# A change to a kernel

A Trainium2 kernel in Tile. Each change is traced through the code before it is run; then its result is given, and at the end why.

## The inputs

From the reference program:

~~~python
D_MODEL = 1024
BATCH = 1
SEQ = 1024
DEPTH = 1
HEAD_DIM = 64
ATTN_GROUPS = ((128, 1), (512, 4), (2048, 16))
N_GROUPS = len(ATTN_GROUPS)
ATTN_HEADS_PER_GROUP = 4
ATTN_GROUP_WIDTH = ATTN_HEADS_PER_GROUP * HEAD_DIM
Q_BLOCK = 128
ROPE_THETA = 10000.0
RWKV_HEADS = 8
RWKV_WIDTH = RWKV_HEADS * HEAD_DIM
DECAY_LORA = 32
ICLR_LORA = 32
GATE_LORA = 96
RWKV_GN_EPS = 64e-5
D_FF = 4 * D_MODEL
PLE_DIM = 256
NORM_EPS = 1e-6
ATTN_QKV_COLS = 3 * N_GROUPS * ATTN_GROUP_WIDTH
RWKV_SPLITS = (RWKV_WIDTH, 2 * RWKV_WIDTH, 3 * RWKV_WIDTH,
               3 * RWKV_WIDTH + DECAY_LORA, 3 * RWKV_WIDTH + DECAY_LORA + ICLR_LORA)
RWKV_COLS = 3 * RWKV_WIDTH + DECAY_LORA + ICLR_LORA + GATE_LORA
GATE_COLS = 2 * D_MODEL
IN_COLS = ATTN_QKV_COLS + RWKV_COLS + GATE_COLS
kernel_name = 'hybrid_dilated_attn_rwkv7_gated_block'
~~~

The reference program's inputs, by name, type and shape:

~~~text
x: float32 [1, 1024, 1024]
p: float32 [1, 1, 1024, 256]
mix_pre_norm: float32 [1, 1024]
w_in: float32 [1, 1024, 6048]
rwkv_mu: float32 [1, 1696]
rwkv_w0: float32 [1, 512]
rwkv_w2: float32 [1, 32, 512]
rwkv_a0: float32 [1, 512]
rwkv_a2: float32 [1, 32, 512]
rwkv_g2: float32 [1, 96, 512]
rwkv_k_k: float32 [1, 512]
rwkv_k_a: float32 [1, 512]
rwkv_r_k: float32 [1, 8, 64]
rwkv_ln_w: float32 [1, 512]
rwkv_ln_b: float32 [1, 512]
w_attn_up: float32 [1, 256, 1024]
w_rwkv_up: float32 [1, 512, 1024]
w_out: float32 [1, 1024, 1024]
mix_post_norm: float32 [1, 1024]
ffn_pre_norm: float32 [1, 1024]
w_ff_in: float32 [1, 1024, 4096]
w_ff_out: float32 [1, 4096, 1024]
ffn_post_norm: float32 [1, 1024]
w_ple: float32 [1, 256, 1024]
w_ple_gate: float32 [1, 1024, 1024]
ple_post_norm: float32 [1, 1024]
~~~

## The kernel

This version passes the check below. Parts that the changes do not touch are left out, as marked.

~~~python
import math
from contextlib import ExitStack
import numpy as np
import concourse.bass as bass
import concourse.tile as tile
from concourse import mybir
from concourse._compat import with_exitstack
F32 = mybir.dt.float32
F32R = mybir.dt.float32r
AF = mybir.ActivationFunctionType
OP = mybir.AluOpType
AX = mybir.AxisListType
PSUM = bass.MemoryType.PSUM
DRAM = bass.MemoryType.DRAM
D = 1024
T = 1024
KT = D // 128
HD = 64
DILS = (1, 4, 16)
CH = 64
NCH = T // CH
RW = 512
NU = RW // 128
FF = 4096
EPS = 1e-6
GN_EPS = 64e-5
DECAY = math.exp(-0.5)
SCALE = HD ** -0.5
NEG = -1e30
MM = 0.2135
TABLE = {AF.Exp: 0, AF.Sqrt: 1, AF.Sigmoid: 2, AF.Tanh: 2}
C_ID, C_MASK, C_BLK, C_RST, C_EPS, C_GN = 0, 128, 256, 384, 448, 449
N_CS0 = 450
C_BAND, C_BD, C_SEL = N_CS0, N_CS0 + 256, N_CS0 + 384
N_CST = C_SEL + 768
P_MUR, P_MUK, P_MUV, P_MUX, P_W0, P_A0, P_KK, P_KA, P_RK, P_LW, P_LB = (
    0, 4, 8, 12, 14, 18, 22, 26, 30, 34, 38)
N_PRM = 42
class Engine:
    def __init__(self, eng, order, fixed, per):
        self.eng, self.order, self.fixed, self.per = eng, order, fixed, per
        self.end, self.table = 0.0, None
    def __getattr__(self, name):
        f = getattr(self.eng, name)
        def call(*a, **kw):
            n = max(math.prod(x.shape[1:]) for x in a if hasattr(x, "shape"))
            o = self.order
            us = self.fixed + n * self.per
            if name == "activation" and a[2] in TABLE and self.table != TABLE[a[2]]:
                us += 1.3
                self.table = TABLE[a[2]]
            self.end = max(self.end, o.t) + us
            o.dep = max(self.end, o.dep + us, o.t + 0.2 + us)
            return f(*a, **kw)
        return call
class Order:
    def __init__(self):
        self.t = self.dep = 0.0
        self.chains = []
        self.dense = []
        self.cur = self.nxt = None
        self.busy = {}
    def spawn(self, gen, prio=1, after=0.0):
        self.chains.append([self.t + after, prio, gen])
        self.chains.sort(key=lambda c: c[1])
    def add(self, body, load=None, gate=None, late=False):
        self.dense.append((gate, load, body, late))
    def pick(self):
        for i, (gate, load, body, late) in enumerate(self.dense):
            if gate() if gate else i == 0:
                del self.dense[i]
                return body(*load()) if load else body(), late
        return None
    def ahead(self):
        if self.nxt is None:
            self.nxt = self.pick()
    def fill(self):
        if self.cur is None:
            self.cur, self.nxt = self.nxt or self.pick(), None
            if self.cur is None:
                return False
            if not self.cur[1]:
                self.ahead()
        try:
            self.dep = self.t
            d = next(self.cur[0])
        except StopIteration:
            self.cur = None
            return self.fill()
        self.t += d
        self.dep = self.t
        return d > 0
    def run(self):
        while self.chains or self.cur or self.dense or self.nxt:
            for c in self.chains:
                if c[0] <= self.t:
                    try:
                        self.dep = self.t
                        d = next(c[2])
                        c[0] = self.dep + 0.2 if d is None else self.t + d
                    except StopIteration:
                        self.chains.remove(c)
                    break
            else:
                if not self.fill():
                    self.t = max(self.t + 0.1, min((c[0] for c in self.chains), default=0.0))
                    assert self.t < 1e4
    def until(self, t):
        return max(t - self.t, 0.0) + 0.3
    def free(self, *tags):
        while any(self.busy.get(g, 0.0) > self.t for g in tags):
            yield max(min(self.busy.get(g, 0.0) for g in tags) - self.t, 0.05)
    def first(self, tags):
        return min(tags, key=lambda g: self.busy.get(g, 0.0))
    def hold(self, tag):
        self.busy[tag] = self.dep + 0.2
@with_exitstack
def layer(ctx: ExitStack, tc: tile.TileContext, x, pT, wz, wup, w_out, wff1, w_ff2, w_ple, w_pleg,
          lora, prm, gains, cst, rope, out):
    nc = tc.nc
    PE, SY = nc.tensor, nc.sync
    sch = Order()
    V = Engine(nc.vector, sch, 0.07, 0.00104)
    S = Engine(nc.scalar, sch, 0.18, 0.0007)
    G = Engine(nc.gpsimd, sch, 0.08, 0.0022)
    ctx.enter_context(tc.manual_schedule(engines={mybir.EngineType.PE}))
    const = ctx.enter_context(tc.tile_pool(name="const", bufs=1))
    small = ctx.enter_context(tc.tile_pool(name="small", bufs=4))
    wpool = ctx.enter_context(tc.tile_pool(name="w", bufs=2))
    dram = ctx.enter_context(tc.tile_pool(name="dram", bufs=1, space=DRAM))
    o_scr = [dram.tile([128, T], F32, name=f"oscr{w}") for w in range(NU)]
    g_scr = [dram.tile([128, T], F32, name=f"gscr{j}") for j in range(16)]
    h_scr = [dram.tile([128, D], F32, name=f"hscr{i}") for i in range(8)]
    sa_scr = [dram.tile([128, T], F32, name=f"sascr{w}") for w in range(2 * NU)]
    bv_scr = [dram.tile([128, T], F32, name=f"bvscr{w}") for w in range(NU)]
    og_scr = [dram.tile([128, T], F32, name=f"ogscr{w}") for w in range(NU)]
    done = set()
    def mm(out_, a, b, us, start=True, stop=True):
        PE.matmul(out_, a, b, start=start, stop=stop)
        sch.t += us
        sch.dep = sch.t
    def tr(out_, a, us, idn=None):
        PE.transpose(out_, a, ident if idn is None else idn)
        sch.t += us
        sch.dep = sch.t
    def mm3(ps, pairs):
        n = len(pairs)
        for i, (ah, al, bh, bl) in enumerate(pairs):
            PE.matmul(ps, ah, bh, start=i == 0, stop=False)
            yield MM
            PE.matmul(ps, ah, bl, start=False, stop=False)
            yield MM
            PE.matmul(ps, al, bh, start=False, stop=i == n - 1)
            yield MM
    def now(gen):
        for us in gen:
            sch.t += us
            sch.dep = sch.t
    def wait(cond):
        while not cond():
            yield 0.3
    def chain_bank(shape, name, tags=("m0", "m1")):
        tag = sch.first(tags)
        yield from sch.free(tag)
        return psum.tile(shape, F32, name=name, tag=tag), tag
    def wload(src, n=1024):
        raw = wpool.tile([128, 1024], F32, name="wr")
        SY.dma_start(raw[:, :n], src)
        hi = wpool.tile([128, 1024], F32R, name="wh")
        S.activation(hi[:, :n], raw[:, :n], AF.Copy)
        lo = wpool.tile([128, 1024], F32R, name="wl")
        G.tensor_tensor(lo[:, :n], raw[:, :n], hi[:, :n], OP.subtract)
        return hi, lo
    def rstd_of(ss, name):
        r = small.tile([128, 1], F32, name=name)
        S.activation(r, ss, AF.Sqrt, bias=eps, scale=1.0 / D)
        V.reciprocal(r, r)
        return r
    psum = ctx.enter_context(tc.tile_pool(name="ps", bufs=1, space=PSUM))
    ust = ExitStack()
    upool = ust.enter_context(tc.tile_pool(name="u", bufs=1, side="right"))
    uT = [[upool.tile([128, KT, 512], F32R, name=f"u{p}{h}") for h in range(2)] for p in "hl"]
    def zbank():
        return psum.tile([128, 512], F32, name="z", tag="z", bufs=3)
    def zhalf(ps, hi, lo, h):
        yield from mm3(ps, [(hi[:, k * 128:k * 128 + 128], lo[:, k * 128:k * 128 + 128],
                             uT[0][h][:, k, :], uT[1][h][:, k, :]) for k in range(KT)])
    edges = const.tile([128, 2], F32, name="edges")
    zl = [[], []]
    with tc.tile_pool(name="xin", bufs=1) as xp:
        xts = [xp.tile([128, D], F32, name=f"xt{i}") for i in range(8)]
        def load_x(*tiles):
            for i in tiles:
                SY.dma_start(xts[i], x[i * 128:(i + 1) * 128, :])
        g1 = xp.tile([1, D], F32, name="g1")
        SY.dma_start(g1, gains[0:1, :])
        load_x(0)
        cs = const.tile([128, N_CS0], F32, name="cs")
        SY.dma_start(cs, cst[:, 0:N_CS0])
        ident = cs[:, C_ID:C_ID + 128]
        eps = cs[:, C_EPS:C_EPS + 1]
        load_x(1)
        one = xp.tile([1, 128], F32, name="one")
        V.memset(one, 1.0)
        warm = xp.tile([1, 128], F32, name="warm")
        S.activation(warm, one, AF.Sqrt)
        g0 = xp.tile([128, D], F32, name="g0")
        for b, c in enumerate((slice(0, 512), slice(512, 1024))):
            ps = psum.tile([128, 512], F32, name="gb", tag=f"s{b + 2}")
            mm(ps, one, g1[:, c], 0.86)
            S.activation(g0[:, c], ps, AF.Copy)
        tp = [0]
        ub = {}
        def stats(i):
            ss = small.tile([128, 1], F32, name="ss")
            us = xp.tile([128, D], F32, name="us", bufs=4)
            S.activation(us, xts[i], AF.Square, accum_out=ss)
            ub[i] = us, rstd_of(ss, "rs")
        def u_tile(i):
            h, ts = i // 4, slice((i % 4) * 128, (i % 4) * 128 + 128)
            us, r = ub[i]
            V.scalar_tensor_tensor(us, xts[i], r, g0, op0=OP.mult, op1=OP.mult)
            for b in range(2):
                ps = psum.tile([128, 4, 128], F32, name="tp", tag=("m0", "m1", "s1", "s2")[tp[0] % 4])
                tp[0] += 1
                for k in range(4):
                    tr(ps[:, k, :], us[:, (4 * b + k) * 128:(4 * b + k + 1) * 128], 0.11)
                o = (slice(None), slice(4 * b, 4 * b + 4), ts)
                S.activation(uT[0][h][o], ps, AF.Copy)
                V.tensor_tensor(uT[1][h][o], ps, uT[0][h][o], OP.subtract)
        def z_quarter(n, q):
            h, ts = q // 2, slice((q % 2) * 256, (q % 2) * 256 + 256)
            if q % 2 == 0:
                zl[h].append(psum.tile([128, 512], F32, name="z", tag="s3") if h and n else zbank())
            hi, lo = wl[n]
            now(mm3(zl[h][n][:, ts], [(hi[:, k * 128:k * 128 + 128], lo[:, k * 128:k * 128 + 128],
                                       uT[0][h][:, k, ts], uT[1][h][:, k, ts]) for k in range(KT)]))
        stats(0)
        stats(1)
        u_tile(0)
        wl = [wload(wz[0])]
        load_x(2)
        u_tile(1)
        stats(2)
        wl.append(wload(wz[1]))
        load_x(3, 4, 5, 6, 7)
        pr = const.tile([128, N_PRM], F32, name="pr")
        SY.dma_start(pr, prm)
        omu = const.tile([128, 14], F32, name="omu")
        V.tensor_scalar(omu, pr[:, 0:14], -1.0, 1.0, op0=OP.mult, op1=OP.add)
        oka = const.tile([128, NU], F32, name="oka")
        V.tensor_scalar(oka, pr[:, P_KA:P_KA + NU], -1.0, 1.0, op0=OP.mult, op1=OP.add)
        for q in range(4):
            for n in range(2):
                i = 2 * q + 2 + n
                z_quarter(n, q)
                if i < 7:
                    stats(i + 1)
                if i < 8:
                    u_tile(i)
    rt = ctx.enter_context(tc.tile_pool(name="rt", bufs=1, reuse_waits="tile"))
    TAGN = {"BT": 2048, "TM0": 4096, "TM1": 4096, "AR0": 2048, "AR1": 2048, "BK": 2048, "UV": 2048,
            "v": 1024, "r": 1024, "k": 1024, "Ep": 1024, "En": 1024, "a": 1024, "kk": 1024,
            "px": 1024, "pg": 512, "ex": 512, "py": 512, "gst": 512}
    BUFS = {"gst": 2}
    def rtile(shape, name, tag, dt=F32):
        n = 1
        for d in shape[1:]:
            n *= d
        assert n <= TAGN[tag], (shape, tag)
        return rt.tile(shape, dt, name=name, tag=tag, bufs=BUFS.get(tag, 1))
    def shift_half(dst, ps, h, mu, om, edge):
        lo, hi = h * 512, h * 512 + 512
        S.activation(dst[:, lo:hi], ps, AF.Copy, scale=om)
        if h == 0:
            V.tensor_copy(edge, ps[:, 511:512])
        else:
            V.scalar_tensor_tensor(dst[:, lo:lo + 1], edge, mu, dst[:, lo:lo + 1], op0=OP.mult, op1=OP.add)
        V.scalar_tensor_tensor(dst[:, lo + 1:hi], ps[:, 0:511], mu, dst[:, lo + 1:hi],
                               op0=OP.mult, op1=OP.add)
    def add_z(wi, evac, gate=None):
        def body(hi, lo):
            for h in range(2):
                ps = zbank()
                yield from zhalf(ps, hi, lo, h)
                evac(h, ps)
        sch.add(body, lambda: wload(wz[wi]), gate)
    def add_gate(j):
        def evac(h, ps):
            st = rtile([128, 512], "gst", "gst")
            S.activation(st, ps, AF.Copy)
            SY.dma_start(g_scr[j][:, h * 512:(h + 1) * 512], st)
        add_z(32 + j, evac, lambda: True)
    wst = rtile([128, RW], "wst", "py")
    SY.dma_start(wst, lora[0:128])
    wsh = rtile([128, RW], "wsh", "ex", F32R)
    V.tensor_copy(wsh, wst)
    V.tensor_tensor(wsh[64:96], wst[64:96], wsh[64:96], OP.subtract)
    a2l = rtile([128, RW], "a2l", "pg", F32R)
    V.tensor_tensor(a2l[96:128], wst[96:128], wsh[96:128], OP.subtract)
    g2 = rtile([128, RW], "g2", "BK")
    g2r = rtile([128, 2, RW], "g2r", "UV", F32R)
    SY.dma_start(g2[0:96], lora[128:224])
    V.tensor_copy(g2r[0:96, 0], g2[0:96])
    V.tensor_tensor(g2r[0:96, 1], g2[0:96], g2r[0:96, 0], OP.subtract)
    xw = rtile([128, T], "xw", "px")
    xg = rtile([128, T], "xg", "Ep")
    for h in range(2):
        for n, t in ((0, xw), (1, xg)):
            ps = zl[h][n]
            c = slice(P_MUX + n, P_MUX + n + 1)
            shift_half(t, ps, h, pr[:, c], omu[:, c], edges[:, n:n + 1])
    xwh = rtile([128, T], "xwh", "AR1", F32R)
    xgr = rtile([128, 2, T], "xgr", "BT", F32R)
    xgh, xgl = xgr[:, 0], xgr[:, 1]
    lst = rtile([128, 8, 512], "lst", "TM1")
    def lora_out():
        S.activation(xw[0:96], xw[0:96], AF.Tanh)
        S.activation(xwh, xw, AF.Copy)
        V.tensor_tensor(xwh[32:64], xw[32:64], xwh[32:64], OP.subtract)
        S.activation(xg[0:96], xg[0:96], AF.Sigmoid)
        S.activation(xgh, xg, AF.Copy)
        V.tensor_tensor(xgl[0:96], xg[0:96], xgh[0:96], OP.subtract)
        V.tensor_tensor(xgh[96:128], xg[96:128], xgh[96:128], OP.subtract)
        yield 8.0
        i = 0
        for w in range(NU):
            sl = slice(w * 128, w * 128 + 128)
            for n in range(3):
                dst = (sa_scr[2 * w], sa_scr[2 * w + 1], og_scr[w])[n]
                for h in range(2):
                    hs = slice(h * 512, h * 512 + 512)
                    ps, tag = yield from chain_bank([128, 512], "lo", ("m0", "m1", "s1", "s2", "s3"))
                    if n == 0:
                        mm(ps, wsh[0:96, sl], xwh[0:96, hs], MM)
                    elif n == 1:
                        mm(ps, wsh[96:128, sl], xwh[96:128, hs], MM, stop=False)
                        mm(ps, wsh[96:128, sl], xgh[96:128, hs], MM, start=False, stop=False)
                        mm(ps, a2l[96:128, sl], xwh[96:128, hs], MM, start=False)
                    else:
                        now(mm3(ps, [(g2r[0:96, 0, sl], g2r[0:96, 1, sl], xgh[0:96, hs], xgl[0:96, hs])]))
                    st = lst[:, i % 8]
                    i += 1
                    if n < 2:
                        bc = (P_W0, P_A0)[n] + w
                        S.activation(st, ps, AF.Sigmoid, bias=pr[:, bc:bc + 1])
                    else:
                        S.activation(st, ps, AF.Copy)
                    sch.hold(tag)
                    SY.dma_start(dst[:, hs], st)
                    if w:
                        yield 1.0
            done.add(("lo", w))
    RKV = {}
    def add_rkv(w):
        RKV[w] = {}
        for n, nm, pc in ((0, "r", P_MUR), (1, "k", P_MUK), (2, "v", P_MUV)):
            def evac(h, ps, nm=nm, pc=pc):
                d = RKV[w]
                if h == 0:
                    d["x" + nm] = rtile([128, T], nm, nm)
                    d["e" + nm] = small.tile([128, 1], F32, name="edge")
                shift_half(d["x" + nm], ps, h, pr[:, pc + w:pc + w + 1], omu[:, pc + w:pc + w + 1],
                           d["e" + nm])
                if h:
                    d[nm] = d["x" + nm]
            add_z(2 + 3 * w + n, evac, lambda nm=nm: w == 0 or (nm, w - 1) in done)
    blk = cs[:, C_BLK:C_BLK + 128]
    mask = cs[:, C_MASK:C_MASK + 128]
    rst = cs[:, C_RST:C_RST + 64]
    def head_sums(src, hs):
        ps, tag = yield from chain_bank([128, 512], "hs")
        mm(ps, blk, src[:, hs], 0.86)
        return ps, tag
    halves = (slice(0, 512), slice(512, 1024))
    SB3 = [const.tile([128, 128], F32, name=f"S{i}") for i in range(2)]
    for t in SB3:
        V.memset(t, 0.0)
    c3 = lambda t: t.rearrange("p (c t) -> p c t", c=NCH)
    U = {}
    def elementwise(w):
        yield from wait(lambda: ("lo", w) in done)
        pc = lambda c: pr[:, c + w:c + w + 1]
        En = rtile([128, T], "En", "En")
        Ep = rtile([128, T], "Ep", "Ep")
        a = rtile([128, T], "a", "a")
        SY.dma_start(En, sa_scr[2 * w])
        SY.dma_start(a, sa_scr[2 * w + 1])
        yield from wait(lambda: "r" in RKV[w] and "k" in RKV[w])
        r, k = RKV[w]["r"], RKV[w]["k"]
        AR = rtile([128, NCH, 128], "AR", f"AR{w % 2}")
        BK = rtile([128, NCH, 128], "BK", "BK")
        kk = rtile([128, T], "kk", "kk")
        S.activation(kk, k, AF.Square, scale=pc(P_KK))
        d0 = sch.dep
        S.activation(BK[:, :, 64:128], c3(a), AF.Identity, scale=pc(P_KA), bias=oka[:, w:w + 1])
        for c in range(NCH):
            V.tensor_tensor_scan(Ep[:, c * 64:c * 64 + 64], rst, En[:, c * 64:c * 64 + 64], 0.0,
                                 op0=OP.mult, op1=OP.add)
        d1 = sch.dep
        yield sch.until(d0)
        ps, tag = yield from chain_bank([128, 512], "hs")
        for i in range(8):
            mm(ps[:, 2 * i:2 * i + 2], kk[:, i * 128:(i + 1) * 128], cs[:, C_BLK:C_BLK + 128:64], 0.215)
        rn = small.tile([128, 16], F32, name="rn", bufs=1)
        V.tensor_scalar(rn, ps[:, 0:16], 1e-24, None, op0=OP.max)
        sch.hold(tag)
        S.activation(rn, rn, AF.Sqrt)
        V.reciprocal(rn, rn)
        for b in range(2):
            S.activation(kk[:, halves[b]].rearrange("p (a c) -> p a c", c=64),
                         rn[:, 8 * b:8 * b + 8, None].to_broadcast([128, 8, 64]), AF.Copy)
        d0 = sch.dep
        V.tensor_tensor(BK[:, :, 64:128], BK[:, :, 64:128], c3(k), OP.mult)
        sch.dep = max(d1, S.end)
        S.activation(En, Ep, AF.Exp, scale=DECAY)
        S.activation(Ep, Ep, AF.Exp, scale=-DECAY)
        d1 = sch.dep
        wc = small.tile([128, NCH], F32, name="wc", bufs=2)
        V.tensor_copy(wc, Ep[:, 63::64])
        G.tensor_tensor(BK[:, :, 0:64], c3(a), c3(En), OP.mult)
        G.tensor_tensor(AR[:, :, 64:128], c3(r), c3(Ep), OP.mult)
        d2 = sch.dep
        yield sch.until(d0)
        for hs in halves:
            ps, tag = yield from chain_bank([128, 512], "bc")
            for i in range(4):
                tr(ps[:, i * 128:(i + 1) * 128], kk[:, hs][:, i * 128:(i + 1) * 128], 0.11)
            V.scalar_tensor_tensor(kk[:, hs], k[:, hs], pc(P_KK), ps, op0=OP.mult, op1=OP.mult)
            sch.hold(tag)
        done.add(("k", w))
        sch.dep = max(sch.dep, d1)
        V.scalar_tensor_tensor(AR[:, :, 1:64], c3(kk)[:, :, 1:64], -1.0, c3(Ep)[:, :, 0:63],
                               op0=OP.mult, op1=OP.mult)
        V.tensor_scalar(AR[:, :, 0], kk[:, 0::64], -1.0, None, op0=OP.mult)
        V.tensor_tensor(BK[:, :, 64:128], BK[:, :, 64:128], c3(En), OP.mult)
        yield None
        V.tensor_tensor(BK[:, :, 0:64], BK[:, :, 0:64], c3(kk), OP.mult)
        TM = rtile([128, 2, NCH, 128], "TM", f"TM{w % 2}")
        yield sch.until(max(sch.dep, d2))
        for g in range(4):
            cg = slice(4 * g, 4 * g + 4)
            for h in range(2):
                hp = slice(64 * h, 64 * h + 64)
                yield from sch.free(f"m{h}")
                ps = psum.tile([128, 4, 128], F32, name="A", tag=f"m{h}")
                for c in range(4):
                    mm(ps[:, c, :], BK[hp, 4 * g + c, :], AR[hp, 4 * g + c, :], 0.215)
                V.tensor_tensor(TM[:, h, cg, :], ps, mask[:, None, :].to_broadcast([128, 4, 128]), OP.mult)
                sch.hold(f"m{h}")
# ... lines 451 to 455 left out
    def bonus(w, r):
        yield from wait(lambda: "v" in RKV[w])
        v = RKV[w]["v"]
        pss = []
        for hs in halves:
            ps, tag = yield from head_sums(r, hs)
            V.tensor_tensor(r[:, hs], ps, v[:, hs], OP.mult)
            sch.hold(tag)
        SY.dma_start(bv_scr[w], r)
        done.add(("r", w))
    def invert(w):
        TA = U[w]["TM"][:, :, :, 0:64].rearrange("p h c t -> p (h c) t")
        Mp = rtile([64, 32, 32], "Mp", "a")
        X = rtile([64, 32, 32], "X", "kk")
# ... lines 470 to 484 left out
        TQ = rtile([64, 32, 32], "TQ", "Ep")
# ... lines 486 to 491 left out
        for b in range(2):
            ps, tag = yield from chain_bank([128, 16, 32], "tq")
            for i in range(16):
                p = 16 * b + i
                mm(ps[32:64, i, :], TA[0:32, p, 32:64], TQ[0:32, p, :], 0.09)
            V.tensor_copy(TQ[32:64, 16 * b:16 * b + 16, :], ps[32:64])
            sch.hold(tag)
        yield None
        for b in range(2):
            ps, tag = yield from chain_bank([128, 16, 32], "tr")
            for i in range(16):
                p = 16 * b + i
                mm(ps[0:32, i, :], TQ[32:64, p, :], TA[32:64, p, 32:64], 0.09)
            V.tensor_copy(TA[0:32, 16 * b:16 * b + 16, 32:64], ps[0:32])
            sch.hold(tag)
        done.add(("T", w))
    def before_scan(w):
# ... lines 509 to 511 left out
        UV = d["UV"] = rtile([128, NCH, 128], "UV", "UV")
        BT = d["BT"] = rtile([128, NCH, 128], "BT", "BT")
# ... lines 514 to 529 left out
    def scan(w):
# ... lines 531 to 535 left out
        for c in range(NCH):
            if c % 4 == 0:
                tag = ("s1", "s3")[(c // 4) % 2]
                yield from sch.free(tag)
                zy = psum.tile([128, 4, 128], F32, name="zy", tag=tag)
            q = zy[:, c % 4, :]
            if c:
                mm(q, AR[:, c, :], St, 0.215, stop=False)
            for h in range(2):
                hv = slice(64 * h, 64 * h + 64)
                mm(q[0:64, hv], TM[64:128, h, c, 0:64], UV[64:128, c, hv], 0.107, start=c == 0 and h == 0,
                   stop=h == 1)
            zs = small.tile([64, 128], F32, name="zs", bufs=2)
            V.tensor_copy(zs, q[0:64])
            d0 = sch.dep
            if 0 < c < NCH - 1:
                sw = small.tile([128, 128], F32, name="sw", bufs=1)
                S.activation(sw, St, AF.Copy, scale=wc[:, c:c + 1])
            yield sch.until(d0)
            u = psum.tile([64, 128], F32, name="uu", tag="s2")
            for h in range(2):
                hv = slice(64 * h, 64 * h + 64)
                mm(u[:, hv], TM[0:64, h, c, 0:64], zs[:, hv], 0.107)
            V.tensor_copy(UV[0:64, c, :], u)
            yield None
            if c < NCH - 1:
                s3 = psum.tile([128, 64], F32, name="s3", tag="s2")
                for h in range(2):
                    hp = slice(64 * h, 64 * h + 64)
                    mm(s3[hp, :], BT[:, c, hp], UV[:, c, hp], 0.107)
            for h in range(2):
                hv = slice(64 * h, 64 * h + 64)
                mm(q[64:128, hv], TM[:, h, c, 64:128], UV[:, c, hv], 0.107, start=c == 0 and h == 0,
                   stop=h == 1)
            if c < NCH - 1:
# ... lines 571 to 585 left out
    def post(w, i, zy, yq):
# ... lines 587 to 593 left out
        mc = small.tile([128, 8], F32, name="mc", bufs=2)
# ... lines 595 to 603 left out
        vc = small.tile([128, 8], F32, name="vc", bufs=2)
# ... lines 605 to 610 left out
        ps, tag = yield from chain_bank([128, 4, 64], "yt")
# ... lines 612 to 620 left out
    def prepare(w):
        yield from elementwise(w)
        yield from invert(w)
    def rwkv():
        yield from prepare(0)
        for w in range(NU):
            yield from wait(lambda: ("T", w) in done)
            yield from before_scan(w)
            if w + 1 < NU:
                sch.spawn(prepare(w + 1), 1)
            yield from scan(w)
    GORD = (2, 1, 0)
    A = {}
    rope_t, MD, NAT = {}, {}, {}
    def attn_ok(n, x):
        if n == 0:
            return ("S", NU - 2) in done and ("T", NU - 1) in done and (x < 2 or ("v", NU - 1) in done)
        if n == 1:
            return ("T", NU - 1) in done and attn_ok(0, x) and (x < 2 or ("vk", 0) in done)
        return ("B", n - 2) in done and (x < 2 or ("vk", n - 1) in done)
    def add_attn(n):
# ... lines 642 to 644 left out
        L = T // d
        base = 14 + (g * 2 + hp) * 3
        A[n] = {}
        def permuted(dst, ps, h):
            S.activation(dst.rearrange("p (r i) -> p i r", r=d)[:, h * (L // 2):(h + 1) * (L // 2), :],
                         ps.rearrange("p (i r) -> p i r", r=d), AF.Copy)
# ... lines 651 to 668 left out
        def v_evac(h, ps):
            if h == 0:
                A[n]["vx"] = rtile([128, T], "v", "v")
            permuted(A[n]["vx"], ps, h)
            if h == 1:
                A[n][2] = A[n]["vx"]
                A[n]["t"] = sch.dep
# ... lines 676 to 678 left out
    def attention():
# ... lines 680 to 683 left out
        def stat(n=4):
            c = col[0]
            col[0] += 8 * n
            return st[:, c:c + 8 * n].rearrange("p (a b) -> p a b", b=n)
        OTA = rtile([128, 2, 2, T], "OTA", "TM0")
        OTB = rtile([128, 2, 2, T], "OTB", "TM1")
        OT = {g: (OTA[:, 0], OTA[:, 1], OTB[:, 0])[i] for i, g in enumerate(GORD)}
        SB = rtile([128, 4, 2, 256], "SB", "BK")
        PB = rtile([128, 4, 4, 128], "PB", "UV")
        vkb = rtile([128, 2, 8, 128], "vkb", "BT")
        def turn(n):
            yield from wait(lambda: 2 in A[n])
            yield sch.until(A[n]["t"])
            for b in range(2):
                ps, tag = yield from chain_bank([128, 4, 128], "av", ("s1", "s2"))
                for i in range(4):
                    tr(ps[:, i, :], A[n][2][:, (4 * b + i) * 128:(4 * b + i + 1) * 128], 0.107)
                S.activation(vkb[:, n % 2, 4 * b:4 * b + 4, :], ps, AF.Copy)
                sch.hold(tag)
            done.add(("vk", n))
# ... lines 704 to 718 left out
    def unit(n, g, hp, o, vk, SB, PB, amask):
        d = DILS[g]
        L = T // d
        q, k = A[n][0], A[n][1]
        band, bdm = amask[:, 0:256], amask[:, 256:384]
        B = {}
        def scores(b0):
            yield from sch.free("m0", "m1")
            sps = [psum.tile([128, 2, 256], F32, name="sc", tag=f"m{h}") for h in range(2)]
            for b in (b0, b0 + 1):
# ... lines 729 to 731 left out
                for h in range(2):
                    hs = slice(64 * h, 64 * h + 64)
                    mm(sps[h][:, b % 2, :w_], q[hs, b * 128:(b + 1) * 128], k[hs, k0:k0 + w_], w_ / 600)
                B[b] = (first, w_, k0)
            for b in (b0, b0 + 1):
# ... lines 737 to 744 left out
                nm = small.tile([128, 2], F32, name="nm")
# ... lines 746 to 751 left out
        for b0 in range(0, 8, 2):
            if b0 < 6:
                yield from scores(b0 + 2)
            for b in (b0, b0 + 1):
# ... lines 756 to 759 left out
                tp = psum.tile([128, 4, 128], F32, name="pt", tag=tag)
# ... lines 761 to 763 left out
                P = PB[:, b % 4]
# ... lines 765 to 770 left out
            for b in (b0, b0 + 1):
                P, nk, k0, t1 = B[b]
                yield sch.until(t1)
                if b % 4 == 0:
                    yield from sch.free("s3")
                    po = psum.tile([128, 4, 128], F32, name="po", tag="s3")
                for h in range(2):
                    hs = slice(64 * h, 64 * h + 64)
                    for j in range(nk):
                        mm(po[hs, b % 4, :], vk[:, k0 // 128 + j, hs], P[:, 2 * h + j, :], 0.215,
                           start=j == 0, stop=j == nk - 1)
            if b % 4 == 3:
# ... lines 783 to 807 left out
        ps, tag = yield from chain_bank([128, 64], "rc")
# ... lines 809 to 814 left out
    def combine(OT, OA, stat):
# ... lines 816 to 851 left out
        for b in range(2):
            hs = halves[b]
            for hp in range(2):
                o = OA[:, hp, hs]
                for g in (2, 1, 0):
                    ps, tag = yield from chain_bank([128, 512], "cb", ("m0", "m1", "s3"))
                    mm(ps, sel[0:64, 2 * g + hp, :], row[:, hs], MM)
                    x_ = OT[g][:, hp, hs]
                    if g == 2:
# ... lines 861 to 871 left out
    E_RN = 3.5
    SC_Z, SC_U, SC_S = 0.6, 0.6, 0.9
    AT_E, AT_P = 2.6, 0.9
# ... lines 875 to 885 left out
    def mgpool():
        if not mg_:
            ust.close()
            mg_["p"] = ctx.enter_context(tc.tile_pool(name="mg", bufs=1, side="right", reuse_waits="tile"))
        return mg_["p"]
    def mtile(p, h, shape, name, dt):
        return mgpool().tile(shape, dt, name=name, tag=f"mt{p}{h}")
# ... lines 893 to 895 left out
    def bank(tags=("s1", "s2", "s3")):
        zi[0] += 1
        return psum.tile([128, 512], F32, name="bk", tag=tags[zi[0] % len(tags)])
    def load_or(w, eng):
        raw = wpool.tile([128, 1024], F32, name="wr")
        SY.dma_start(raw, o_scr[w])
        hl = rtile([128, 2, T], "orw", ("AR0", "AR1", "BK", "UV")[w], F32R)
        S.activation(hl[:, 0], raw, AF.Copy)
        eng.tensor_tensor(hl[:, 1], raw, hl[:, 0], OP.subtract)
        orT[w] = (hl[:, 0], hl[:, 1])
    def merge(j):
        def load():
            hi, lo = wload(wup[j], 768)
            if j % 2 == 0:
                gt = [rtile([128, T], "g", t) for t in ("a", "kk")]
            else:
                gt2 = rtile([128, 2, T], "g", "BT")
                gt = [gt2[:, 0], gt2[:, 1]]
            for n in range(2):
                SY.dma_start(gt[n], g_scr[2 * j + n])
                S.activation(gt[n], gt[n], AF.Sigmoid)
            return hi, lo, gt
        def body(hi, lo, gt):
# ... lines 919 to 925 left out
            for h, hs in enumerate(halves):
                ps = bank(("s1", "s2"))
                yield from mm3(ps, [wk[2 + i] + (orT[i][0][:, hs], orT[i][1][:, hs]) for i in range(NU)])
                V.tensor_tensor(gr[:, hs], gr[:, hs], ps, OP.mult)
            for h, hs in enumerate(halves):
                while ("A", h) not in done or sch.t < OA_t[h]:
                    yield 0.0
                if mT[0][h] is None:
                    for p in range(2):
                        mT[p][h] = mtile("hl"[p], h, [128, KT, 512], f"mt{p}{h}", F32R)
                ps = zbank()
                yield from mm3(ps, [wk[i] + (oh[:, hs], ol[:, hs]) for i, (oh, ol) in enumerate(oaT)])
                V.tensor_tensor(ga[:, hs], ga[:, hs], ps, OP.mult)
# ... lines 939 to 946 left out
    GA, GB = ("TM0", "TM1"), ("AR0", "AR1", "BK", "UV")
    GC = ("BT", "r", "k", "Ep", "En", "a", "kk")
    def pieces(tags, name, dt):
        out_ = []
        for tag in tags:
            n = TAGN[tag] // 1024
            t = rtile([128, n, 1024], name, tag, dt)
            out_ += [t[:, i] for i in range(n)]
        return out_
    class Split:
        def __init__(self, pcs):
            self.p = [k2(t) for t in pcs]
        def __getitem__(self, key):
            _, k, t = key
            return self.p[k // 2][:, k % 2, t]
    def wsplit(raw_src, outs, shape=None, eng=G):
        raw = wpool.tile([128, 1024], F32, name="wr")
        raw = k2(raw) if shape else raw
        SY.dma_start(raw, raw_src)
        for hi, lo, sl in outs:
            S.activation(hi, raw if sl is None else raw[:, sl], AF.Copy)
            eng.tensor_tensor(lo, raw if sl is None else raw[:, sl], hi, OP.subtract)
    def wo_half(c, tags):
        pcs = pieces(tags, f"wo{c}", F32R)
        res = []
        for i in range(4):
            hi, lo = k2(pcs[i]), k2(pcs[4 + i])
            wsplit(w_out[256 * i:256 * i + 256, halves[c]].rearrange("(k p) c -> p k c", p=128),
                   [(hi, lo, None)], 2, V)
            res += [(hi[:, k, :], lo[:, k, :]) for k in range(2)]
        return res
    def tok(i):
        return i // 4, slice((i % 4) * 128, (i % 4) * 128 + 128)
    wo = {}
    y0 = {}
    ss0 = const.tile([128, 8], F32, name="ss0")
    def out_0(i):
        def body():
            h, ts = tok(i)
            if i == 1:
                wo[1] = wo_half(1, GB)
            ps = zbank()
            yield from mm3(ps, [(mT[0][h][:, k, ts], mT[1][h][:, k, ts]) + wo[0][k] for k in range(KT)])
            if i % 2 == 0:
                y0[i // 2] = rtile([128, 2, 512], "y0", ("r", "k", "Ep", "En")[i // 2])
            y = y0[i // 2][:, i % 2]
            V.tensor_copy(y, ps)
            jk = rtile([128, 512], "jk", "gst")
            S.activation(jk, y, AF.Square, accum_out=ss0[:, i:i + 1])
        sch.add(body)
    def out_1(i):
        def body():
            h, ts = tok(i)
            if i == 0:
# ... lines 1001 to 1006 left out
                fT[0][0], fT[1][0] = Split(pc[0:4]), Split(pc[4:8])
            ps = zbank()
            SY.dma_start(gn["x"][i % 2], x[i * 128:(i + 1) * 128, :])
            yield from mm3(ps, [(mT[0][h][:, k, ts], mT[1][h][:, k, ts]) + wo[1][k] for k in range(KT)])
# ... lines 1011 to 1014 left out
    def ss2(srcs, jks):
        sc = small.tile([128, 2], F32, name="sc")
        for c in range(2):
            S.activation(jks[c], srcs[c], AF.Square, accum_out=sc[:, c:c + 1])
        ss = small.tile([128, 1], F32, name="ss")
        V.tensor_tensor(ss, sc[:, 0:1], sc[:, 1:2], OP.add)
        return rstd_of(ss, "rs")
# ... lines 1022 to 1038 left out
    def mixed(i, ps):
# ... lines 1040 to 1046 left out
        ss = small.tile([128, 1], F32, name="ss")
# ... lines 1048 to 1064 left out
    NG = FF // 512
    def ff1_half(ps, hi, lo, h):
        return mm3(ps, [(hi[:, k * 128:(k + 1) * 128], lo[:, k * 128:(k + 1) * 128],
                         fT[0][h][:, k, slice(0, 512)], fT[1][h][:, k, slice(0, 512)]) for k in range(KT)])
    def ff1_evac(ps, j, h):
        if not h1:
            for p in range(2):
                h1.append(mtile("hl"[p], 1, [128, 4, 2, 512], f"h1{p}", F32R))
        f1 = rtile([128, 512], "f1", "gst")
        f2 = rtile([128, 512], "f2", ("ex", "py")[h])
        S.activation(f1, ps, AF.Relu)
        V.tensor_tensor(f2, f1, f1, OP.mult)
        S.activation(h1[0][:, j, h, :], f2, AF.Copy)
        V.tensor_tensor(h1[1][:, j, h, :], f2, h1[0][:, j, h, :], OP.subtract)
    def load_w2(g, k):
        if not w2:
            w2.extend(pieces(GB, "w2", F32R))
        r0 = (4 * g + k) * 128
        wsplit(w_ff2[r0:r0 + 128, :], [(w2[k], w2[4 + k], full)])
    def ff1(g, j):
        def body(hi, lo):
            for h in range(2):
                ps = zbank()
                yield from ff1_half(ps, hi, lo, h)
                ff1_evac(ps, j, h)
            load_w2(g, j)
        sch.add(body, lambda: wload(wff1[4 * g + j]))
    def ff1_first():
        def body(w_a, w_b):
            for h in range(2):
                while sch.t < t_f.get(4 * h + 3, 1e9):
                    yield 0.0
                for j, w in enumerate((w_a, w_b)):
                    if h and j:
                        sch.ahead()
                    ps = zbank()
                    yield from ff1_half(ps, *w, h)
                    ff1_evac(ps, j, h)
            for j in range(2):
                load_w2(0, j)
# ... lines 1105 to 1123 left out
    P = {}
    def last_weights():
        pg = pieces(GA, "wpg", F32R)
        P["wpg"] = [[Split(pg[4 * p:4 * p + 4]), mtile("hl"[p], 0, [128, KT, 512], "wpg", F32R)]
                    for p in range(2)]
        wpg = P["wpg"]
        for k in range(KT):
            wsplit(w_pleg[k * 128:(k + 1) * 128, :],
                   [(wpg[0][c][:, k, slice(0, 512)], wpg[1][c][:, k, slice(0, 512)], halves[c])
                    for c in range(2)])
        P["g3"] = rtile([128, D], "g3", "v")
        SY.dma_start(P["g3"], gains[3:4, :].to_broadcast([128, D]))
    def ple_weights():
        pq = pieces(GB, "pq", F32R)
        P["p"], P["w"] = (pq[0:2], pq[2:4]), (pq[4:6], pq[6:8])
        P["sg"] = mtile("h", 1, [128, 4, D], "sgr", F32)
        P["jk"] = mtile("l", 1, [128, 4, D], "jkr", F32)
        P["g4"] = P["jk"][:, 0]
        SY.dma_start(P["g4"], gains[4:5, :].to_broadcast([128, D]))
        for k in range(2):
            wsplit(pT[k * 128:(k + 1) * 128, :], [(P["p"][0][k], P["p"][1][k], full)])
            wsplit(w_ple[k * 128:(k + 1) * 128, :], [(P["w"][0][k], P["w"][1][k], full)])
    hT = {}
    def finish(i):
# ... lines 1148 to 1156 left out
        hi = wpool.tile([128, KT, 128], F32R, name="wh")
        lo = wpool.tile([128, KT, 128], F32R, name="wl")
        yield from put_T(a, hi, lo, 0)
        hT[i] = (hi, lo, sch.dep + 0.1)
    def gate_mm(i):
        def body():
            if i == 0:
                ple_weights()
            hi, lo, t0 = hT[i]
            wpg = P["wpg"]
            for c in range(2):
                ps = zbank()
                yield from mm3(ps, [(hi[:, k, :], lo[:, k, :], wpg[0][c][:, k, slice(0, 512)],
                                     wpg[1][c][:, k, slice(0, 512)]) for k in range(KT)])
                S.activation(P["sg"][:, i % 4, halves[c]], ps, AF.Sigmoid)
            done.add(("G", i))
        sch.add(body, None, lambda: i in hT and sch.t >= hT[i][2])
    def e_mm(i):
        def body():
            ts = slice(i * 128, i * 128 + 128)
            sg = P["sg"][:, i % 4]
            sc = small.tile([128, 2], F32, name="sc")
# ... lines 1179 to 1185 left out
            ss = small.tile([128, 1], F32, name="ss")
# ... lines 1187 to 1194 left out
    M_LAT, P_LAT = 7.5, 6.0
# ... lines 1196 to 1212 left out
_INS = ["x", "pT", "wz", "wup", "w_out", "wff1", "w_ff2", "w_ple", "w_pleg", "lora", "prm", "gains",
        "cst", "rope"]
def _constants():
# ... lines 1216 to 1238 left out
    for g, d in enumerate(DILS):
        order = np.arange(T).reshape(T // d, d).T.reshape(-1)
        rope[g, 0] = np.tile(cos[:, order], (4, 1))
        rope[g, 1] = np.tile(np.concatenate([-sin[:, order], sin[:, order]]), (2, 1))
    return c, rope
def _tiles(w, cols):
    k, n = w.shape[0] // 128, w.shape[1] // 128
    return np.ascontiguousarray(w.reshape(k, 128, n, 128).transpose(2, 1, 0, 3).reshape(n, 128, k * 128))
def _layout(inp):
    g = {k: np.asarray(v) for k, v in inp.items()}
    w = g["w_in"][0]
    A, R = 3 * 768, 1696
    wa, wr, wg = w[:, :A], w[:, A:A + R], w[:, A + R:]
# ... lines 1252 to 1290 left out
def kernel(**inputs):
# ... lines 1292 to 1297 left out
    for name in _INS:
        a = np.ascontiguousarray(lay[name])
        arrays[f"in_{name}_dram"] = a
        args.append(nc.dram_tensor(f"in_{name}_dram", a.shape, mybir.dt.from_np(a.dtype),
                                   kind="ExternalInput").ap())
    args.append(nc.dram_tensor("out_0_dram", (T, D), F32, kind="ExternalOutput").ap())
# ... lines 1304 to 1308 left out
~~~

## The check

Each version is built for the chip and then run in the instruction-level simulator with its race detector on. The run must end, and the outputs must be finite and agree with the reference within bounds. A version can fail by a data race, a semaphore race, a deadlock, NaN or inf, wrong values, a read of memory that it has not written, or a refusal by the build. The simulator fills memory that was never written with NaN and refuses most reads of bytes that still belong to an earlier tile. Tile gives a tile its slot at its first write; tiles of one tag take their slots in the order in which the code first writes them, while other ready work may be reordered; a deadlock over slots is found when the kernel is built.

## Change 1, to the kernel above

~~~diff
--- before.py
+++ after.py
@@ -194,21 +194,26 @@
                 SY.dma_start(xts[i], x[i * 128:(i + 1) * 128, :])
         g1 = xp.tile([1, D], F32, name="g1")
         SY.dma_start(g1, gains[0:1, :])
-        load_x(0)
+        load_x(0, 1)
         cs = const.tile([128, N_CS0], F32, name="cs")
         SY.dma_start(cs, cst[:, 0:N_CS0])
         ident = cs[:, C_ID:C_ID + 128]
         eps = cs[:, C_EPS:C_EPS + 1]
-        load_x(1)
         one = xp.tile([1, 128], F32, name="one")
         V.memset(one, 1.0)
         warm = xp.tile([1, 128], F32, name="warm")
         S.activation(warm, one, AF.Sqrt)
+        keep = psum.tile([128, 128], F32, name="keep", tag="s1")
+        def keep_warm(n):
+            for i in range(n):
+                mm(keep, one, one, 0.107)
+        keep_warm(9)
         g0 = xp.tile([128, D], F32, name="g0")
         for b, c in enumerate((slice(0, 512), slice(512, 1024))):
             ps = psum.tile([128, 512], F32, name="gb", tag=f"s{b + 2}")
             mm(ps, one, g1[:, c], 0.86)
             S.activation(g0[:, c], ps, AF.Copy)
+        keep_warm(20)
         tp = [0]
         ub = {}
         def stats(i):
@@ -237,10 +242,12 @@
                                        uT[0][h][:, k, ts], uT[1][h][:, k, ts]) for k in range(KT)]))
         stats(0)
         stats(1)
-        u_tile(0)
         wl = [wload(wz[0])]
         load_x(2)
+        u_tile(0)
+        keep_warm(4)
         u_tile(1)
+        keep_warm(8)
         stats(2)
         wl.append(wload(wz[1]))
         load_x(3, 4, 5, 6, 7)
~~~

### Trace

1. Hunks in order.
   - `load_x(0)` becomes `load_x(0, 1)`, and the later `load_x(1)` goes. This touches `xts[0]`, `xts[1]` and the sync queue.
   - New PSUM tile `keep`, [128,128] F32, tag "s1", and a helper that issues `mm(keep, one, one, 0.107)` n times. `keep_warm(9)` runs before the `gb` loop and `keep_warm(20)` after it.
   - `wload(wz[0])` and `load_x(2)` move ahead of `u_tile(0)`. `keep_warm(4)` follows `u_tile(0)` and `keep_warm(8)` follows `u_tile(1)`.

2. Moved loads. `xts` has eight separately named tiles, so no slot is shared. `cs` is still fetched before any reader: `eps` is read in `rstd_of` from `stats(0)`, and `ident` in `tr` from `u_tile(0)`. Both follow `SY.dma_start(cs, cst[:, 0:N_CS0])` in the code, and Tile draws the dependency from that write. This closes.

3. Moved `wload(wz[0])`. It takes the first of two slots each for `wr`, `wh` and `wl`; `wload(wz[1])` takes the second. Its source is an external input, and `z_quarter` reads `wl[0]` only in the later loop. Neither `u_tile(0)` nor `stats` touches `wpool`. No wait turns back on itself here.

4. Operands of the new matmul. `one` is [1,128] F32, written by `V.memset(one, 1.0)` before the first call. With lhsT = rhs = `one`, K = 1, M = 128 and N = 128, which matches `keep`. The output takes 512 bytes in one bank, in PSUM, which is where the Trainium skill's PSUM page says TensorE must write. Every call has start and stop set, so each overwrites, and nothing reads `keep`. The operands are legal.

5. Bank budget. `z` has 3 buffers, and m0, m1, s1, s2, s3 have one each: 8 banks. `keep` reuses the tag "s1" at `bufs=1`, so there is no growth. It does mean that "s1" has a single slot, held by `keep` from its first write in `keep_warm(9)`.

6. Do the `gb` tiles meet `keep`? Their tags are `f"s{b + 2}"`, that is s2 and s3. They do not, so `keep_warm(20)` may run with `keep` still in s1.

7. Who takes "s1" next? The tag list in `u_tile` is `("m0", "m1", "s1", "s2")[tp[0] % 4]`, with `tp[0]` starting at 0.
   - `u_tile(0)`: b=0 has index 0, m0; b=1 has index 1, m1. Afterwards `tp[0]` is 2.
   - `keep_warm(4)`: four writes to `keep`, still the owner of s1.
   - `u_tile(1)`: b=0 has index 2, tag s1; b=1 has index 3, tag s2.
   So the third `tp` tile is first written into s1 by the transpose in `u_tile(1)`, b=0, k=0.

8. Can that transpose get the slot? With one slot under "s1", it needs `keep` released, and a tile's release depends on all its accessors. Those are the 9 + 20 + 4 matmuls, already issued, and also the 8 of `keep_warm(8)`, which stands after `u_tile(1)` and writes the same `keep`.

9. Could the scheduler hoist those 8 matmuls above the transpose, since their operands are ready? The line `tc.manual_schedule(engines={mybir.EngineType.PE})` keeps the tensor queue in the written order, and `mm` and `tr` both issue on `PE` directly. The order on PE is: 4 `keep` matmuls, transposes of `u_tile(1)`, 8 `keep` matmuls. The transpose waits for a release that needs the 8 matmuls, and the 8 matmuls stand behind the transpose on the same queue. That is a cycle, independent of timing.

10. Does a fresh slot or a fresh `keep` break it? `keep` is created once, outside the helper, so the later calls name the same tile. "s1" gets no `bufs` argument in either place, and the pool has `bufs=1`. Nothing printed opens the cycle.

11. Remaining places. In the quarter loop `u_tile(2)` returns to m0/m1 and `u_tile(3)` to s1/s2; no `keep_warm` call follows there. `z_quarter` uses `z` and, for h=1 and n=1, s3, which is clear of `keep`. The change to `sch.t` through `mm` only shifts the estimates. The left-out bodies do not bear on this opening section.

12. Weighing. The one fault found is the slot cycle on "s1": the third `tp` tile against `keep`, which is still used by `keep_warm(8)`. It holds on every schedule, because PE order is fixed, and it is met when slots are assigned, before any data is computed. The forecast is a deadlock over slots, found at the build.

Verdict before the run: it deadlocks (chance of passing: 4 in 100).

### Result

The version deadlocked.

~~~text
DeadlockException: Deadlock detected!
Tile tp_220 (needed by I-221, InstMatmult from kernel.py::143) is waiting for a slot of tag 's1' of pool 'ps' (bufs=1); all of that tag's slots are held by keep_144.
Tile us_382 (needed by I-383, InstActivation from kernel.py::54) is waiting for a slot of tag 'us' (without tag= or offset=, a tile's tag is its name) of pool 'xin' (bufs=4); all of that tag's slots are held by us_188, us_243, us_291, us_337.
Tile wr_747 (needed by I-748, InstDMACopy from kernel.py::168) is waiting for a slot of tag 'wr' (without tag= or offset=, a tile's tag is its name) of pool 'w' (bufs=2); all of that tag's slots are held by wr_626, wr_632.
Tile wh_628 (needed by I-629, InstActivation from kernel.py::54) is waiting for a slot of tag 'wh' (without tag= or offset=, a tile's tag is its name) of pool 'w' (bufs=2); all of that tag's slots are held by wh_195, wh_250.
If the tiles on a line above must be live at the same time, raise bufs= for their tag or give some of them another tag.
  line 1311, in kernel: with _tile.TileContext(nc) as tc:
~~~

## Trying a fix

Steps 8 to 10 found this fault: keep_144 holds the only slot of tag 's1', tp_220 of u_tile(1) wants it, and keep_warm(8) still writes keep behind that transpose. The us, wr and wh lines follow from the stalled PE order. Changing the tag of keep is one cure.

~~~diff
--- before.py
+++ after.py
@@ -204,5 +204,5 @@
         warm = xp.tile([1, 128], F32, name="warm")
         S.activation(warm, one, AF.Sqrt)
-        keep = psum.tile([128, 128], F32, name="keep", tag="s1")
+        keep = psum.tile([128, 128], F32, name="keep", tag="z", bufs=3)
         def keep_warm(n):
             for i in range(n):
~~~

Tag "z" has three slots and no z tile is written until z_quarter(0, 0), after keep_warm(8). The first two z tiles fit beside keep, and the third, at q = 2, comes after its last matmul; the fourth uses s3. PSUM stays at 8 banks, since bufs=3 matches zbank. All 41 warming matmuls remain, and s1 is free for tp. The small risk is a second fault that the deadlock hid, in the moved loads or in a tile nobody reads. Chance of passing: 92 in 100.

The patched version passed the check.

The run confirms that moving `keep` to tag "z" ends the cycle, and the sole edit is thereby tested; the patched version was not run on a chip. It cures the fault for the check, keeps every warming call and adds no order that matters, since the third `z` tile is written after the last `keep` matmul anyway. A fresh tile under "s1" in each call would also open the cycle, but `keep_warm(8)` would then wait for a `tp` tile to be read out.

## Why change 1 failed

The deciding rule comes from Tile and from the code: a slot is given back only after all accessors of its tile, and `tc.manual_schedule(engines={mybir.EngineType.PE})` keeps the tensor queue in written order. Before the change every `tp` tile on this tag had its transposes and both its readers inside one pass of the loop in `u_tile`, so no later tensor instruction was needed to free the slot.

On a chip. The build stops while the instructions are being ordered, so no program exists and nothing reaches a chip.

The trace in hindsight. The forecast was right. Steps 7 to 9 decided it, and they hold: they find the tile that wants the slot, the later calls that keep it from being released, and the fixed tensor order between them.

Recounted: 3 `z` buffers plus five single tags make 8 banks; `tp[0]` is 2 on entry to `u_tile(1)` and 4 on leaving it, so `u_tile(2)` starts again at m0. Step 10's question, whether a fresh slot or a fresh `keep` breaks the cycle, is settled for the failing version by the message's `bufs=1` and single holder. Step 11 sets the left-out bodies aside, and the decision does not rest on them. The patched version passed, so the moved loads hid no second fault that the check finds.

To carry over. When a tile created once is used by several calls of a helper and shares its tag with other tiles, find its last use on an engine kept in written order. Then check whether that engine must, before that use, wait for another tile of the tag that can get no slot but this one's; with `bufs=1` any other tile of the tag is such a tile.
